# Transformer layer with paged attention, depthwise convolution, gated merge and feed-forward

A Trainium2 kernel in raw Bass, and a series of changes to it. Each change is traced through the code, then its result is given.

The kernel runs one layer over 512 prompt tokens and 64 decode tokens as five programs, one each for the sync, GpSimd, ScalarE, VectorE and TensorE queues, ordered only by hand-placed semaphores. Weights stream through a two-slot ring, are split into high and low parts by ScalarE and VectorE, and are multiplied on TensorE as three products that accumulate in PSUM. Old keys and values are paged in, compressed by 32-tap matmuls over `cc`, and used with the other branches in a loop over `UNITS` of scores, exponentials, scaling and values. A 31-tap depthwise convolution runs on VectorE for three channel tiles and on GpSimd for the fourth, followed by a layer norm, a gated merge and a feed-forward block. SBUF buffers are placed by column, so `cc`, `cprod`, `probs`, `pT`, `oh` and `ol` share space from column `I` onward, and the semaphore counts are what keep their uses apart.

## The inputs

The reference program's inputs, by name, type and shape:

~~~text
x_prompt: float32 [1, 512, 1024]
x_sample: float32 [8, 8, 1024]
cache_kv: float32 [1, 20, 128, 4, 2, 64]
state_kv_win: float32 [1, 8, 256, 2, 2, 64]
state_conv: float32 [1, 8, 30, 512]
state_ffn: float32 [1, 8, 2, 5632]
page_table: int32 [8, 2]
norm_mix_pre: float32 [1, 1024]
norm_mix_post: float32 [1, 1024]
norm_ffn_pre: float32 [1, 1024]
norm_ffn_post: float32 [1, 1024]
w_in: float32 [1, 1024, 4376]
w_phi_k: float32 [1, 2048, 64]
b_phi_k: float32 [1, 64]
w_phi_v: float32 [1, 2048, 64]
b_phi_v: float32 [1, 64]
w_attn_out: float32 [1, 512, 1024]
conv_w: float32 [1, 31, 512]
conv_b: float32 [1, 512]
conv_ln_g: float32 [1, 512]
conv_ln_b: float32 [1, 512]
w_conv_out: float32 [1, 512, 1024]
w_out: float32 [1, 1024, 1024]
w_up: float32 [1, 1024, 5632]
ffn_conv_w: float32 [1, 3, 5632]
ffn_conv_b: float32 [1, 5632]
w_down: float32 [1, 2816, 1024]
~~~

## The kernel

This version passes the check below. Parts that the changes do not touch are left out, as marked.

~~~python
from contextlib import ExitStack
import concourse.bass as bass
from concourse import mybir
F32 = mybir.dt.float32
F32R = mybir.dt.float32r
BF16 = mybir.dt.bfloat16
I32 = mybir.dt.int32
ALU = mybir.AluOpType
ACT = mybir.ActivationFunctionType
AX = mybir.AxisListType
P = 128
D = 1024
KT = D // P
SEQ = 512
DB, DT = 8, 8
NS = DB * DT
NT = SEQ + NS
TT = 5
HALF = NT // 2
PAST = 256
PAGE = 128
NPG = DB * PAST // PAGE
HEADS, KVH, G, HD = 8, 2, 4, 64
CL, CS = 32, 16
NCP = (SEQ - CL) // CS + 1
NCS = (PAST + DT - CL) // CS + 1
CC_T = SEQ + DB * PAST
NCALL = (CC_T - CL) // CS + 1
CH = 512
CT = CH // P
CW = 31
HIST = CW - 1
SB_S = HIST + DT
EXT = HIST + SEQ + DB * SB_S
FF = 2816
FT = FF // P
FW = 3
UEXT = 2 + SEQ + DB * (2 + DT)
CEXT = UEXT - 2
EPS = 1e-6
NEG = -1e30
TINY = 1e-30
OFF_KV = 512
OFF_GATE = OFF_KV + 6 * 128
OFF_GLU = OFF_GATE + 24
OFF_MRG = OFF_GLU + 2 * CH
IN_W = OFF_MRG + 2 * D
ROWS = [P] * 4 + [NS]
P_FW = 0
P_CW = P_FW + FW * 2 * FT
P_FB = P_CW + CW * CT
P_CB = P_FB + 2 * FT
P_GPRE = P_CB + CT
P_GFFN = P_GPRE + KT
P_LNG = P_GFFN + KT
P_LNB = P_LNG + CT
P_ALL = P_LNB + CT
S_GLU = 0
S_KV = S_GLU + 2 * CT
S_Q = S_KV + 6
S_GATE = S_Q + 4
S_MRG = S_GATE + 1
S_OUT = S_MRG + 3 * KT
S_UP = S_OUT + KT
S_DOWN = S_UP + 2 * FT
S_END = S_DOWN + FT
MRG_DMAS = [1, 1, 3]
S_CMP_K = S_KV + 3
S_CMP_V = S_Q + 1
S_CST = S_KV + 4
S_TOK = S_Q
SEQ_GROUPS = [(0, 3), (3, 3), (6, 2)]
def slot_dmas(s):
    if S_Q <= s < S_GATE:
        return 2
    if S_MRG <= s < S_OUT:
        return MRG_DMAS[(s - S_MRG) % 3]
    return 1
def raw_value(s):
    return 16 * sum(slot_dmas(x) for x in range(s % 2, s + 1, 2))
UNITS = [(i, r, g, c) for i in range(4) for r in range(G) for g in range(KVH) for c in (1, 2)]
UNITS += [(4 + hf, 0, g, c) for hf in range(2) for g in range(KVH) for c in (0, 1, 2)]
NU = len(UNITS)
LAST = [max(n for n, u in enumerate(UNITS) if u[0] == q) for q in range(6)]
FIRST = [min(n for n, u in enumerate(UNITS) if u[0] == q) for q in range(6)]
def width(n):
    q, _, _, c = UNITS[n]
    return (q + 1) * P if q < 4 else (DB * NCS if c == 0 else PAST + NS)
def build_layer(nc, x_prompt, x_sample, cache_kv, state_kv_win, state_conv, state_ffn, page_table,
# ... lines 90 to 95 left out
    with ctx:
        base = (nc.sbuf_base + 63) // 32 * 32
        def at(name, shape, dt, col):
            return nc.alloc_sbuf_tensor_at(name, shape, dt, offset=base + 4 * col)
        A = 0
        B = A + 2 * KT * NT
        C = B + 6 * 1024
        DD = C + 4 * NT
        E = DD + 6 * NT
        FV = E + TT * 768
        GK = FV + NPG * P
        H = GK + 2 * DB * PAST
        I = H + NPG * P
        J = I + 4096 + 2 * CC_T + 2 * 768
        K = J + CT * EXT + CT * NT
# ... lines 111 to 119 left out
        ktok = at("ktok", [P, TT, 768], F32, E)
        par_raw = at("par_raw", [P, 3, P], F32, E)
        scv = at("scv", [P, 2, CH], F32, E + 384)
        sg = at("sg", [P, NT], F32, E + 384 + 1024)
        gT = at("gT", [24, NT], F32, I + 7680)
        vwin = at("vwin", [P, NPG, P], F32, FV)
        kpast = at("kpast", [P, 2, DB * PAST], F32, GK)
        vsel = at("vsel", [P, NPG, P], F32, H)
        phi = at("phi", [P, CL, P], F32, I)
        cc = at("cc", [P, 2, CC_T], F32, I + 4096)
        page = at("page", [P, 2, 768], F32, I + 4096 + 2 * CC_T)
        cst = at("cst", [P, 3, CH], F32, I + 4096 + 2 * CC_T)
        oh = at("oh", [P, G, NT], F32R, I)
        ol = at("ol", [P, G, NT], F32R, I + G * NT)
        probs = at("probs", [P, 3, 512], F32, I + 4608)
        cprod = at("cprod", [P, 2, NT], F32, I + 4608)
        pT = at("pT", [P, 3, 512], F32, I + 6144)
        pcT = at("pcT", [NCP, 2, HEADS, P], F32, I + 7680)
        sc = at("sc", [P, HEADS, NCP], F32, I + 9728)
        se = at("se", [P, HEADS, NCP], F32, I + 9728 + 256)
        sm = at("sm", [P, HEADS, NCP], F32, I + 9728 + 512)
        ext = at("ext", [P, CT, EXT], F32, J)
        yc = at("yc", [P, CT, NT], F32, J + CT * EXT)
        lnsq = at("lnsq", [P, CT, NT], F32, DD)
        lnv = at("lnv", [P, NT], F32, DD + CT * NT)
        lnr = at("lnr", [P, NT], F32, DD + CT * NT + NT)
        ch = at("ch", [P, CT, NT], F32R, FV)
        cl = at("cl", [P, CT, NT], F32R, FV + CT * NT)
        mh = at("mh", [P, KT, NT], F32R, C)
        ml = at("ml", [P, KT, NT], F32R, C + KT * NT)
        ms = at("ms", [P, 2, 2, NT], F32, J)
# ... lines 151 to 170 left out
        def small(name, shape, dt=F32):
            cols = 1
            for d in shape[1:]:
                cols *= d
            if dt == BF16:
                cols = (cols + 1) // 2
            t = at(name, shape, dt, used[0])
            used[0] += (cols + 7) // 8 * 8
            return t
# ... lines 180 to 212 left out
        ps = ctx.enter_context(nc.psum_tensor("ps", [P, 8, 512], F32))
        pf = ps[:, :, :].rearrange("p b n -> p (b n)")
        LO = 512 - HALF
        def pair(q, a=0, b=NT, m=P):
            return pf[0:m, 1024 * q + LO + a:1024 * q + LO + b]
        def sem(name):
            return ctx.enter_context(nc.semaphore(name))
# ... lines 220 to 369 left out
        def mrg_step(b):
            return sum(MRG_DMAS[j % 3] for j in range(6) if (S_MRG + j) % 2 == b)
        def mrg_raw(j):
            return raw_value(S_MRG + j)
        def tap(c, l, part):
            w = par[:, P_CW + l * CT + c:P_CW + l * CT + c + 1]
            if part == 0:
                return w, ext[:, c, l:l + SEQ], yc[:, c, 0:SEQ]
            return (w, ext[:, c, HIST + SEQ:EXT].rearrange("p (b t) -> p b t", t=SB_S)[:, :, l:l + DT],
                    yc[:, c, SEQ:NT].rearrange("p (b t) -> p b t", t=DT))
        block = ctx.enter_context(nc.Block())
        @block.sync
        def _(sp):
# ... lines 383 to 385 left out
            def ring_free(s):
                sp.wait_ge(hi_done, s - 1)
                sp.wait_ge(lo_done, s - 1)
            def col_tile(s, v, c0, n=P):
                if s >= 2:
                    ring_free(s)
                dst = rawk[:, s % 2] if n == P else raw[:, s % 2, 0:KT * n].rearrange("p (k n) -> p k n", n=n)
                sp.dma_start(dst, v[:, :, c0:c0 + n]).then_inc(raw_in[s % 2], 16)
            for c in range(CT):
                col_tile(S_GLU + 2 * c, w_in_v, OFF_GLU + CH + c * P)
# ... lines 396 to 438 left out
            for i in range(TT):
                sp.wait_ge(y_ok, i + 1)
                dst = y_prompt[0, i * P:(i + 1) * P, :] if i < 4 else ys_v
                sp.dma_start(dst, x1[0:ROWS[i], i, :]).then_inc(y_out, 16)
            sp.wait_ge(y_out, 16 * TT)
        @block.gpsimd
        def _(pool):
            pool.dma_start(ptab[:, :], page_table.rearrange("b j -> (b j)").unsqueeze(0)).then_inc(ptab_in, 16)
            init = [0]
            def fill(t, v):
                pool.wait_ge(pool_init, init[0])
                nc.gpsimd.memset(t, v).then_inc(pool_init, 1)
                init[0] += 1
            def select(t, op, fillv, b0, pattern, cm):
                pool.wait_ge(pool_init, init[0])
                nc.gpsimd.affine_select(out=t, in_=t, compare_op=op, fill=fillv, base=b0, pattern=pattern,
                                        channel_multiplier=cm).then_inc(pool_init, 1)
                init[0] += 1
            fill(ident[:, :], 0.0)
            select(ident[:, :], ALU.not_equal, 1.0, 0, [[-1, P]], 1)
            pool.wait_ge(pool_init, init[0])
            nc.gpsimd.tensor_copy(identb[:, :], ident[:, :]).then_inc(const_ok, 1)
            pool.wait_ge(ptab_in, 16)
            def load_page(n):
                if n >= 2:
                    pool.wait_ge(past_t, n - 1)
                    pool.wait_ge(vcopy, 2 * (n - 1))
                pg = pool.value_load(ptab[0:1, n:n + 1], min_val=0, max_val=cache_kv.shape[1] - 1)
                pool.dma_start(page[:, n % 2, 0:512], cache_v[bass.ds(pg, 1)].rearrange("a t n -> (a t) n"))\
                    .then_inc(page_in[n % 2], 16)
                pool.dma_start(page[:, n % 2, 512:768], swin_v[n]).then_inc(page_in[n % 2], 16)
# ... lines 470 to 494 left out
            pool.wait_ge(pool_init, init[0])
            nc.gpsimd.memset(mean_w[:, :], 1.0 / CH).then_inc(const_ok, 1)
            def load_phi(w):
                for g in range(KVH):
                    pool.dma_start(phi[g * HD:(g + 1) * HD, :, g * HD:(g + 1) * HD],
                                   w[0].rearrange("(l h) e -> h l e", h=HD)).then_inc(phi_in, 16)
            load_phi(w_phi_k)
            for g in range(KVH):
                for q, b in enumerate((b_phi_k, b_phi_v)):
                    pool.dma_start(bphi[g * HD:(g + 1) * HD, q:q + 1], b[0].unsqueeze(1)).then_inc(bphi_in, 16)
            for n in range(NPG):
                pool.wait_ge(page_in[n % 2], 32 * (n // 2 + 1))
                nc.gpsimd.tensor_copy(vsel[:, n, :], page[:, n % 2, 384:512]).then_inc(vcopy, 1)
                nc.gpsimd.tensor_copy(vwin[:, n, :], page[:, n % 2, 640:768]).then_inc(vcopy, 1)
                if n + 2 < NPG:
                    load_page(n + 2)
            pool.dma_start(wins_v[:, 0:PAST, :], state_kv_win[0].rearrange("b t a g h -> b t (a g h)"))\
                .then_inc(win_out, 16)
            for j in range(2):
                pool.wait_ge(kv_ok, j + 1)
                nc.gpsimd.tensor_copy(cc[:, j, 0:SEQ], kvT[:, j, 0:SEQ]).then_inc(cc_ok, 1)
            pool.wait_ge(cmp_mm, 1)
            load_phi(w_phi_v)
            pool.wait_ge(hist_ok, 2 * CT)
            pool.wait_ge(glu_ok, CT)
            for l in range(CW):
                for part in range(2):
                    w, src, dst = tap(CT - 1, l, part)
                    if l == 0:
                        nc.gpsimd.tensor_scalar(dst, src, w, par[:, P_CB + CT - 1:P_CB + CT], ALU.mult, ALU.add)\
                            .then_inc(conv_3, 1)
                    else:
                        if l >= 3:
                            pool.wait_ge(conv_3, 2 * (l - 2) + part + 1)
                        prod = cprod[:, l % 2, 0:SEQ] if part == 0 \
                            else cprod[:, l % 2, SEQ:NT].rearrange("p (b t) -> p b t", t=DT)
                        nc.gpsimd.tensor_scalar(prod, src, w, None, ALU.mult).then_inc(conv_prod, 1)
                if l > 0:
                    for part in range(2):
                        dst = tap(CT - 1, l, part)[2]
                        prod = cprod[:, l % 2, 0:SEQ] if part == 0 \
                            else cprod[:, l % 2, SEQ:NT].rearrange("p (b t) -> p b t", t=DT)
                        pool.wait_ge(conv_prod, 2 * (l - 1) + part + 1)
                        pool.wait_ge(conv_3, 2 * (l - 1) + part + 1)
                        nc.gpsimd.tensor_tensor(dst, dst, prod, ALU.add).then_inc(conv_3, 1)
            for i in range(TT):
                pool.wait_ge(ktok_ok, i + 1)
                if i < 4:
                    pool.dma_start(kvp_v[i * P:(i + 1) * P, :], ktok[:, i, 0:512]).then_inc(kv_out, 16)
                    pool.dma_start(winp_v[i * P:(i + 1) * P, :], ktok[:, i, 512:768]).then_inc(kv_out, 16)
                else:
                    pool.dma_start(kvs_v, ktok[0:NS, i, 0:512]).then_inc(kv_out, 16)
                    for b in range(DB):
                        pool.dma_start(wins_v[b, PAST:PAST + DT, :], ktok[b * DT:(b + 1) * DT, i, 512:768])\
                            .then_inc(kv_out, 16)
            for n, (q, r, g, c) in enumerate(UNITS):
                pool.wait_ge(rinv_ok, n + 1)
                gate = gtok[:, q, c * HEADS + g * G + r:c * HEADS + g * G + r + 1] if q < 4 \
                    else gsel[:, q - 4, c * KVH + g:c * KVH + g + 1]
                w = probs[:, n % 3, 0:width(n)]
                nc.gpsimd.tensor_scalar(w, w, rinv[:, n:n + 1], gate, ALU.mult, ALU.mult).then_inc(scaled, 1)
            with pool.Fori(0, KT // 2) as i:
                for j in range(2):
                    pool.wait_ge(m_ok, 2 * i + j)
                    pool.wait_ge(m_mul, 4 * i + 2 * j + 2)
                    nc.gpsimd.tensor_tensor(msum[:, j, :], ms[:, j, 0, :], ms[:, j, 1, :], ALU.add)\
                        .then_inc(m_sum, 1)
            pool.wait_ge(m_ok, KT)
            for i in range(TT):
                src = x_prompt[0, i * P:(i + 1) * P, :] if i < 4 else xs_v
                pool.dma_start(x1[0:ROWS[i], i, :], src).then_inc(x1_in, 16)
            pool.wait_ge(slot_used, S_OUT)
            pool.dma_start(sf[:, :], state_ffn[0].rearrange("b t f -> (b t) f")).then_inc(sf_in, 16)
# ... lines 568 to 589 left out
        def _(act):
# ... lines 591 to 602 left out
            def hi(s):
                act.wait_ge(raw_in[s % 2], raw_value(s))
                if s >= 2:
                    act.wait_ge(slot_used, s - 1)
                n = KT * 24 if s == S_GATE else 1024
                nc.scalar.copy(wh[:, s % 2, 0:n], raw[:, s % 2, 0:n]).then_inc(hi_done, 1)
            for t in range(TT + 1):
# ... lines 610 to 614 left out
                if t >= 1:
                    m = ROWS[t - 1]
                    act.wait_ge(rs_step, 2 * t)
                    nc.scalar.activation(rstd[0:m, t - 1:t], ss[0:m, t - 1:t], ACT.Sqrt).then_inc(rs_ok, 1)
            hi(0)
            hi(1)
            act.wait_ge(par_ok, 2)
            act.wait_ge(sq_done, TT)
            for k in range(KT):
                act.wait_ge(z_full, k + 1)
                nc.scalar.activation(zh[:, k, :], pf[:, 1024 * (k % 2):1024 * (k % 2) + NT], ACT.Copy,
                                     scale=par[:, P_GPRE + k:P_GPRE + k + 1]).then_inc(zhi_ok, 1)
            def cmp_bias(j):
                dst = (kcmp, vcmpT)[j]
                act.wait_ge(cmp_mm, j + 1)
                nc.scalar.activation(dst[:, 0:NCP], ps[:, 4 + j, 0:NCP], ACT.Identity, bias=bphi[:, j:j + 1])\
                    .then_inc(cmp_ok, 1)
                nc.scalar.activation(
                    dst[:, NCP:].rearrange("p (b n) -> p b n", n=NCS),
                    ps[:, 4 + j, SEQ // CS:SEQ // CS + DB * PAST // CS].rearrange("p (b n) -> p b n", b=DB)[:, :, 0:NCS],
                    ACT.Identity, bias=bphi[:, j:j + 1]).then_inc(cmp_ok, 1)
            def state_rows_out():
                act.wait_ge(vcopy, 2 * NPG)
                act.wait_ge(cst_t, 1)
                nc.scalar.copy(cst[96:96 + HIST, 2, :], ps[0:HIST, 5, :]).then_inc(cst_ok, 1)
                for q, (_, nb) in enumerate(SEQ_GROUPS):
                    act.wait_ge(cst_t, q + 2)
                    nc.scalar.copy(cst[0:nb * SB_S, q, :], ps[0:nb * SB_S, 5 + (q + 1) % 3, :]).then_inc(cst_ok, 1)
                act.wait_ge(cst_ok, 4)
                act.dma_start(conv_prompt[0, 0], cst[96:96 + HIST, 2, :]).then_inc(cst_out, 16)
                for b in range(DB):
                    r0 = (b % 3) * SB_S + DT
                    act.dma_start(conv_sample[0, b], cst[r0:r0 + HIST, b // 3, :]).then_inc(cst_out, 16)
            def kv_rows(i):
                act.wait_ge(ktok_t, i + 1)
                nc.scalar.copy(ktok[0:ROWS[i], i, :], pf[0:ROWS[i], 6 * 512:6 * 512 + 768]).then_inc(ktok_ok, 1)
            for s in range(S_MRG):
                hi(s + 2)
                e = s
                if s < S_KV:
                    if s % 2 == 0:
                        act.wait_ge(glu_p, s // 2)
                        act.wait_ge(glu_ok, s // 2)
                        nc.scalar.activation(sg[:, :], pair(e % 2), ACT.Sigmoid).then_inc(sg_ok, 1)
                elif s < S_Q:
                    nc.scalar.copy(kvT[:, s - S_KV, :], pair(e % 2)).then_inc(kv_ok, 1)
                elif s < S_GATE:
                    nc.scalar.mul(qT[:, s - S_Q, :], pair(e % 2), HD ** -0.5).then_inc(q_ok, 1)
                else:
                    nc.scalar.activation(gT[:, :], pair(e % 2, m=24), ACT.Sigmoid).then_inc(gt_ok, 1)
                if s == S_CMP_K + 1:
                    act.wait_ge(bphi_in, 64)
                    cmp_bias(0)
                if s == S_CMP_V + 1:
                    cmp_bias(1)
                if s == S_CST:
                    state_rows_out()
                if s >= S_TOK and s < S_GATE:
                    kv_rows(s - S_TOK)
                if s == S_GATE - 1:
                    kv_rows(TT - 1)
                    act.wait_ge(vc_t, 1)
                    nc.scalar.copy(vcp[:, :], ps[0:NCP, 4, 0:P]).then_inc(vc_ok, 1)
                    nc.scalar.copy(vcs[:, :], ps[0:DB * NCS, 4, P:2 * P]).then_inc(vc_ok, 1)
            act.wait_ge(q_ok, G)
            nc.scalar.copy(qs[:, :, :].rearrange("p h (b r t) -> p (h b) r t", r=G, t=DT),
                           qT[:, :, SEQ:NT].rearrange("p r (b t) -> p b r t", t=DT)).then_inc(qs_ok, 1)
            act.wait_ge(mid_t, 1)
            nc.scalar.copy(gtok[:, 0:4, :], ps[:, 5, 0:96].rearrange("p (i c) -> p i c", c=24)).then_inc(gtok_ok, 1)
            nc.scalar.copy(gtok[0:NS, 4, :], ps[0:NS, 5, 96:120]).then_inc(gtok_ok, 1)
            def cmp_exp(i):
                act.wait_ge(ce_in, i + 1)
                if i >= 1:
                    act.wait_ge(pc_ok, i)
                nc.scalar.activation(se[:, :, :], sc[:, :, :], ACT.Exp).then_inc(ce_ok, 1)
            act.wait_ge(cst_out, 16 * (1 + DB))
            cmp_exp(0)
            act.wait_ge(conv_3, 2 * CW)
            for n in range(NU + 4):
                if n < NU:
                    act.wait_ge(nmax_ok, n + 1)
                    if n >= 3:
                        act.wait_ge(pt_full, n - 2)
                    nc.scalar.activation(probs[:, n % 3, 0:width(n)], ps[:, n % 3, 0:width(n)], ACT.Exp,
                                         bias=nmax[:, n:n + 1], accum_out=esum[:, n:n + 1]).then_inc(exp_ok, 1)
                for i in range(1, 4):
                    if n == FIRST[i] - 6:
                        cmp_exp(i)
                for q in range(6):
                    if n == LAST[q] + 3:
                        act.wait_ge(pv_done, LAST[q] + 1)
                        if q < 4:
                            nc.scalar.copy(oh[:, :, q * P:(q + 1) * P],
                                           ps[:, 5 + q % 2, :].rearrange("p (r t) -> p r t", r=G)).then_inc(oh_ok, 1)
                        else:
                            t0 = SEQ + (q - 4) * (NS // 2)
                            nc.scalar.copy(oh[:, :, t0:t0 + NS // 2].rearrange("p r (b t) -> p b r t", t=DT),
                                           ps[:, 5 + q % 2, 0:P].rearrange("p (b r t) -> p b r t", r=G, t=DT))\
                                .then_inc(oh_ok, 1)
            for c in range(CT):
                act.wait_ge(ln_xc, c + 1)
                nc.scalar.activation(lnsq[:, c, :], yc[:, c, :], ACT.Square).then_inc(ln_sq, 1)
            act.wait_ge(ln_step, 2)
            nc.scalar.activation(lnr[:, :], lnv[:, :], ACT.Sqrt).then_inc(ln_rs, 1)
            act.wait_ge(ln_var, 1)
            for c in range(CT):
                act.wait_ge(ln_xn, c + 1)
                nc.scalar.activation(lnsq[:, c, :], yc[:, c, :], ACT.Silu, bias=par[:, P_LNB + c:P_LNB + c + 1],
                                     scale=par[:, P_LNG + c:P_LNG + c + 1]).then_inc(silu_ok, 1)
            with act.Fori(0, KT // 2) as i:
                for j in range(6):
                    b = (S_MRG + j) % 2
                    act.wait_ge(raw_in[b], 16 * mrg_step(b) * i + mrg_raw(j + 2))
                    act.wait_ge(slot_used, 6 * i + (S_MRG + j + 1))
                    nc.scalar.copy(wh[:, b, :], raw[:, b, :]).then_inc(hi_done, 1)
                    if j % 3 < 2:
                        act.wait_ge(m_sum, 2 * i + j // 3)
                        nc.scalar.activation(ms[:, j // 3, j % 3, :], pair(j % 3), ACT.Sigmoid).then_inc(m_sig, 1)
            for kc in range(KT // 2):
                hi(S_OUT + kc + 2)
            def square(i, half, s_end, junk_i, done):
                if half == 1 and i < TT - 1:
                    act.wait_ge(o_tile if s_end == S_UP else d_tile, i + 1)
                else:
                    act.wait_ge(slot_used, s_end)
                m = ROWS[i]
                nc.scalar.activation(junk_i[0:m], ps[0:m, (half * TT + i) % 8, :], ACT.Square,
                                     accum_out=ssh[0:m, half, i:i + 1]).then_inc(done, 1)
            for i in range(TT):
# ... lines 744 to 746 left out
            for t in range(TT + 2):
                if t < TT:
                    square(t, 1, S_UP, junk[:, t, 512:1024], o_sq)
                    act.wait_ge(rs2_step, 2 * t + 2)
                    m = ROWS[t]
                    nc.scalar.activation(rstd[0:m, t:t + 1], ss[0:m, t:t + 1], ACT.Sqrt).then_inc(rs2, 1)
                if 1 <= t <= TT:
                    i, m = t - 1, ROWS[t - 1]
# ... lines 755 to 758 left out
                if t >= 2:
                    i, m = t - 2, ROWS[t - 2]
                    act.wait_ge(rs3_step, 2 * i + 2)
                    nc.scalar.activation(rstd[0:m, i:i + 1], ss[0:m, i:i + 1], ACT.Sqrt).then_inc(rs3, 1)
                    if i % 2 == 0:
                        act.wait_ge(rs3, i + 1)
# ... lines 765 to 767 left out
            for k in range(KT):
                act.wait_ge(z2_full, k + 1)
                nc.scalar.activation(zh[:, k, :], pf[:, 1024 * (k % 2):1024 * (k % 2) + NT], ACT.Copy,
                                     scale=par[:, P_GFFN + k:P_GFFN + k + 1]).then_inc(z2_hi, 1)
            act.wait_ge(u_pad, 1)
            with act.Fori(0, FT) as i:
# ... lines 774 to 791 left out
            for half in range(2):
                for i in range(TT):
                    jk = junk2[:, i, half * 512:(half + 1) * 512] if i < 4 else junk3[:, half * 512:(half + 1) * 512]
                    square(i, half, S_DOWN + (half + 1) * (FT // 2), jk, d_sq)
                    if half == 1:
                        act.wait_ge(rs4_step, 2 * i + 2)
                        m = ROWS[i]
                        nc.scalar.activation(rstd[0:m, i:i + 1], ss[0:m, i:i + 1], ACT.Sqrt).then_inc(rs4, 1)
                if half == 0:
                    for kc in range(FT // 2, FT - 2):
                        hi(S_DOWN + kc + 2)
        @block.vector
        def _(dve):
            def lo(s):
                dve.wait_ge(hi_done, s + 1)
                n = KT * 24 if s == S_GATE else 1024
                nc.vector.tensor_tensor(wl[:, s % 2, 0:n], raw[:, s % 2, 0:n], wh[:, s % 2, 0:n].bitcast(F32),
                                        ALU.subtract).then_inc(lo_done, 1)
# ... lines 810 to 823 left out
            dve.wait_ge(par_t, 1)
            nc.vector.tensor_copy(par[:, 0:2 * P], ps[:, 6, 0:2 * P]).then_inc(par_ok, 1)
            nc.vector.tensor_copy(par[:, 2 * P:P_ALL], ps[:, 6, 2 * P:P_ALL]).then_inc(par_ok, 1)
            for hf in range(2):
                dve.wait_ge(scv_t, hf + 1)
                for c in range(CT):
                    b0 = HIST + SEQ + 4 * hf * SB_S
                    nc.vector.tensor_copy(
                        ext[:, c, b0:b0 + 4 * SB_S].rearrange("p (b t) -> p b t", t=SB_S)[:, :, 0:HIST],
                        ps[:, 4 + hf, c * 120:(c + 1) * 120].rearrange("p (b t) -> p b t", t=HIST)).then_inc(hist_ok, 1)
            for k in range(KT):
                dve.wait_ge(zhi_ok, k + 1)
# ... lines 836 to 840 left out
            def past(n):
                dve.wait_ge(past_t, n + 1)
                bk = 4 + n % 4
                nc.vector.tensor_copy(cc[:, :, SEQ + n * P:SEQ + (n + 1) * P],
                                      ps[:, bk, 0:256].rearrange("p (j t) -> p j t", j=2)).then_inc(past_ev, 1)
                nc.vector.tensor_copy(kpast[:, :, n * P:(n + 1) * P],
                                      ps[:, bk, 256:512].rearrange("p (j t) -> p j t", j=2)).then_inc(past_ev, 1)
            def conv_taps(done, tiles, l0, l1):
                for l in range(l0, l1):
                    for part in range(2):
                        for n, c in enumerate(tiles):
                            w, src, dst = tap(c, l, part)
                            if l == 0:
                                if part == 0 and n == 0:
                                    dve.wait_ge(hist_ok, 2 * CT)
                                    dve.wait_ge(ext0, 1)
                                    dve.wait_ge(glu_p, tiles[-1] + 1)
                                    dve.wait_ge(glu_ok, tiles[-1] + 1)
                                nc.vector.tensor_scalar(dst, src, w, par[:, P_CB + c:P_CB + c + 1], ALU.mult,
                                                        ALU.add).then_inc(done, 1)
                            else:
                                dve.wait_ge(done, (2 * (l - 1) + part) * len(tiles) + n + 1)
                                nc.vector.scalar_tensor_tensor(dst, src, w, dst, ALU.mult, ALU.add)\
                                    .then_inc(done, 1)
            for s in range(S_MRG):
                lo(s + 2)
                e = s
                if s < S_KV:
                    past(2 * s)
                    past(2 * s + 1)
                    if s % 2:
# ... lines 872 to 874 left out
                        nc.vector.tensor_tensor(ext[:, c, HIST:HIST + SEQ], sg[:, 0:SEQ], pair(e % 2, 0, SEQ),
                                                ALU.mult).then_inc(glu_p, 1)
                        nc.vector.tensor_tensor(
                            ext[:, c, HIST + SEQ:EXT].rearrange("p (b t) -> p b t", t=SB_S)[:, :, HIST:SB_S],
                            sg[:, SEQ:NT].rearrange("p (b t) -> p b t", t=DT),
                            pair(e % 2, SEQ, NT).rearrange("p (b t) -> p b t", t=DT), ALU.mult)\
                            .then_inc(glu_ok, 1)
                for done, tiles in ((conv_01, (0, 1)), (conv_2, (2,))):
                    s0 = S_GLU + 2 * (tiles[-1] + 1)
# ... lines 884 to 886 left out
            def link(ins):
                cstep[0] += 1
                ins.then_inc(cs_step, 1)
                dve.wait_ge(cs_step, cstep[0])
            def cmp_soft(i):
                dve.wait_ge(cs_full, i + 1)
                link(nc.vector.tensor_tensor(
                    sc[:, :, :], ps[:, 7, 0:HEADS * 32].rearrange("p (h n) -> p h n", n=32)[:, :, 0:NCP],
                    cneg[:, i, :].unsqueeze(1).broadcast_to([P, HEADS, NCP]), ALU.add))
                link(nc.vector.tensor_reduce(cmax[:, :], sc[:, :, :], AX.X, ALU.max))
                nc.vector.tensor_tensor(sc[:, :, :], sc[:, :, :],
                                        cmax[:, :].unsqueeze(2).broadcast_to([P, HEADS, NCP]),
                                        ALU.subtract).then_inc(ce_in, 1)
# ... lines 900 to 912 left out
            def cmp_turn(i, hf):
                dve.wait_ge(pct_full, 2 * i + hf + 1)
                if i >= 2:
                    dve.wait_ge(pv_done, LAST[i - 2] + 1)
                nc.vector.tensor_copy(pcT[:, i % 2, 4 * hf:4 * hf + 4, :].rearrange("p h t -> p (h t)"),
                                      ps[0:NCP, 7, :]).then_inc(pct_ok, 1)
# ... lines 919 to 981 left out
            for c in range(CT):
                nc.vector.tensor_tensor(yc[:, c, :], yc[:, c, :], pair(0), ALU.subtract).then_inc(ln_xc, 1)
            dve.wait_ge(ln_var, 1)
            nc.vector.tensor_scalar(lnv[:, :], pair(1), EPS, None, ALU.add).then_inc(ln_step, 1)
            dve.wait_ge(ln_step, 1)
            nc.vector.reciprocal(lnv[:, :], lnv[:, :]).then_inc(ln_step, 1)
            dve.wait_ge(ln_rs, 1)
            dve.wait_ge(ln_sq, CT)
            dve.wait_ge(ln_xc, CT)
            for c in range(CT):
                nc.vector.tensor_tensor(yc[:, c, :], yc[:, c, :], lnr[:, :], ALU.mult).then_inc(ln_xn, 1)
            for c in range(CT):
                dve.wait_ge(silu_ok, c + 1)
                nc.vector.tensor_copy(ch[:, c, :], lnsq[:, c, :]).then_inc(c_step, 1)
                dve.wait_ge(c_step, 2 * c + 1)
                nc.vector.tensor_tensor(cl[:, c, :], lnsq[:, c, :], ch[:, c, :].bitcast(F32), ALU.subtract)\
# ... lines 998 to 1024 left out
            def gained(i, half, sq, out, gain, done):
                dve.wait_ge(sq, half * TT + i + 1)
                m = ROWS[i]
                cols = slice(half * 512, (half + 1) * 512)
                nc.vector.tensor_tensor(out[0:m, i, cols], ps[0:m, (half * TT + i) % 8, :], gain[0:m, cols],
                                        ALU.mult).then_inc(done, 1)
            def first_half(sq, pre):
                dve.wait_ge(sq, TT)
                nc.vector.tensor_scalar(ssh[:, 0, 0:4], ssh[:, 0, 0:4], 1.0 / D, EPS, ALU.mult, ALU.add)\
                    .then_inc(pre, 1)
                nc.vector.tensor_scalar(ssh[0:NS, 0, 4:5], ssh[0:NS, 0, 4:5], 1.0 / D, EPS, ALU.mult, ALU.add)\
                    .then_inc(pre, 1)
            def mean_square(i, sq, pre, step):
                m = ROWS[i]
                dve.wait_ge(sq, TT + i + 1)
                dve.wait_ge(pre, 2)
                nc.vector.scalar_tensor_tensor(ss[0:m, i:i + 1], ssh[0:m, 1, i:i + 1], 1.0 / D, ssh[0:m, 0, i:i + 1],
                                               ALU.mult, ALU.add).then_inc(step, 1)
                dve.wait_ge(step, 2 * i + 1)
                nc.vector.reciprocal(ss[0:m, i:i + 1], ss[0:m, i:i + 1]).then_inc(step, 1)
            def add_normed(i, src, rs, ev, ok):
                m = ROWS[i]
                dve.wait_ge(rs, i + 1)
                dve.wait_ge(ev, TT + i + 1)
                nc.vector.scalar_tensor_tensor(x1[0:m, i, :], src[0:m, i, :], rstd[0:m, i:i + 1], x1[0:m, i, :],
                                               ALU.mult, ALU.add).then_inc(ok, 1)
            dve.wait_ge(gp_in, 16)
            for i in range(TT):
# ... lines 1053 to 1086 left out
            with dve.Fori(0, FT) as i:
                for j in range(2):
# ... lines 1089 to 1095 left out
                    nc.vector.tensor_scalar(hist[:, :, 0:2],
                                            sfT[:, bass.ds(t, 1), :].rearrange("p o (b t) -> p (o b) t", t=2),
                                            1.0, None, ALU.mult).then_inc(u_hist, 1)
                    dve.wait_ge(u_ev[j], 2 * i + 2)
                    nc.vector.tensor_scalar(ulast[:, bass.ds(t, 1), 0:2], u[:, j:j + 1, SEQ:SEQ + 2], 1.0, None,
                                            ALU.mult).then_inc(u_kept, 1)
                    nc.vector.tensor_scalar(
                        ulast[:, bass.ds(t, 1), 2:18].rearrange("p o (b t) -> p (o b) t", t=2),
                        hist[:, :, DT:DT + 2], 1.0, None, ALU.mult).then_inc(u_kept, 1)
                    if j == 0:
                        dve.wait_ge(h_mul, 2 * i)
                    dve.wait_ge(u_hist, 2 * i + j + 1)
                    nc.vector.tensor_scalar(cv[:, j, :], u[:, j, 0:CEXT], par[:, bass.ds(t + P_FW, 1)],
                                            par[:, bass.ds(t + P_FB, 1)], ALU.mult, ALU.add).then_inc(cv_step, 1)
                    for l in (1, 2):
                        dve.wait_ge(cv_step, 6 * i + 3 * j + l)
                        nc.vector.scalar_tensor_tensor(cv[:, j, :], u[:, j, l:l + CEXT],
                                                       par[:, bass.ds(t + P_FW + l * 2 * FT, 1)],
                                                       cv[:, j, :], ALU.mult, ALU.add).then_inc(cv_step, 1)
                dve.wait_ge(h_mul, 2 * i + 2)
                nc.vector.tensor_scalar(hh[:, bass.ds(i, 1), :], hs[:, :].unsqueeze(1), 1.0, None, ALU.mult)\
# ... lines 1117 to 1136 left out
        def _(pe):
            def three(out, a, b, start, stop):
                (ah, al), (bh, bl) = a, b
                nc.tensor.matmul(out, ah, bh, start=start, stop=False)
                nc.tensor.matmul(out, ah, bl, start=False, stop=False)
                return nc.tensor.matmul(out, al, bh, start=False, stop=stop)
            def tile(q, slot, k0, kn, src, m=P, view=None):
                for h in range(2):
                    cols = slice(h * HALF, (h + 1) * HALF)
                    for k in range(kn):
                        if view is None:
                            w = (whk[:, slot, k0 + k, :], wlk[:, slot, k0 + k, :])
                        else:
                            w = (view[0][:, k, :], view[1][:, k, :])
                        last = three(pair(q, h * HALF, (h + 1) * HALF, m), w,
                                     (src[0][:, k, cols], src[1][:, k, cols]), k == 0, k == kn - 1)
                return last
# ... lines 1154 to 1160 left out
            for hf in range(2):
# ... lines 1162 to 1164 left out
                mm.then_inc(scv_t, 1)
            def turn_x(src, full, taken):
                for k in range(KT):
                    if k >= 2:
                        pe.wait_ge(taken, k - 1)
                    for i in range(TT):
                        c0 = 1024 * (k % 2) + i * P
                        mm = nc.tensor.transpose(pf[:, c0:c0 + ROWS[i]], src[0:ROWS[i], i, k * P:(k + 1) * P],
                                                 ident[0:ROWS[i], 0:ROWS[i]])
                    mm.then_inc(full, 1)
                pe.wait_ge(taken, KT)
            pe.wait_ge(xn_ok, TT)
            turn_x(x, z_full, z_ok)
            def past(n):
                pe.wait_ge(page_in[n % 2], 32 * (n // 2 + 1))
                if n == 0:
                    pe.wait_ge(hist_ok, 2 * CT)
                    pe.wait_ge(par_ok, 2)
                if n >= 4:
                    pe.wait_ge(past_ev, 2 * (n - 3))
                for j, c0 in enumerate((0, 128, 256, 512)):
                    mm = nc.tensor.transpose(ps[:, 4 + n % 4, j * P:(j + 1) * P], page[:, n % 2, c0:c0 + P],
                                             ident[:, :])
                mm.then_inc(past_t, 1)
            def compress(j):
                pe.wait_ge(phi_in, 32 * (j + 1))
                pe.wait_ge(cc_ok, j + 1)
                pe.wait_ge(past_ev, 2 * NPG)
                for t in range(CL):
                    mm = nc.tensor.matmul(ps[:, 4 + j, 0:NCALL], phi[:, t, :],
                                          cc[:, j, t:t + CS * (NCALL - 1) + 1:CS],
                                          start=(t == 0), stop=(t == CL - 1))
                mm.then_inc(cmp_mm, 1)
# ... lines 1198 to 1209 left out
            def kv_rows(i):
                if i == 0:
                    pe.wait_ge(kv_ok, 6)
                    pe.wait_ge(cst_ok, 4)
                else:
                    pe.wait_ge(ktok_ok, i)
                for j in range(6):
                    c0 = 6 * 512 + j * P
                    mm = nc.tensor.transpose(pf[0:ROWS[i], c0:c0 + P], kvT[:, j, i * P:i * P + ROWS[i]], ident[:, :])
                mm.then_inc(ktok_t, 1)
            z = (zh, zl)
            for s in range(S_MRG):
                pe.wait_ge(lo_done, s + 1)
                if s >= 2:
# ... lines 1224 to 1226 left out
                    elif t < S_KV:
                        pe.wait_ge(glu_p, t // 2 + 1)
                        pe.wait_ge(glu_ok, t // 2 + 1)
                    elif t < S_Q:
                        pe.wait_ge(kv_ok, t - S_KV + 1)
                    else:
                        pe.wait_ge(q_ok, t - S_Q + 1)
# ... lines 1234 to 1273 left out
            def cmp_turn(i, hf):
                if hf == 0:
                    pe.wait_ge(pc_ok, i + 1)
                else:
                    pe.wait_ge(pct_ok, 2 * i + 1)
                for h in range(4):
                    mm = nc.tensor.transpose(ps[0:NCP, 7, h * P:(h + 1) * P], sm[:, 4 * hf + h, :], ident[:, :])
                mm.then_inc(pct_full, 1)
# ... lines 1282 to 1369 left out
            for n in range(NU + 3):
                if n < NU:
                    scores(n)
                if 2 <= n < NU + 2:
                    turn(n - 2)
                if n >= 3:
                    values(n - 3)
                for i in range(4):
                    if n == FIRST[i] - 8:
                        cmp_scores(i)
                    if n == (FIRST[i] - 3 if i else 1):
                        cmp_turn(i, 0)
                    if n == (FIRST[i] - 1 if i else 2):
                        cmp_turn(i, 1)
            pe.wait_ge(conv_01, 4 * CW)
            pe.wait_ge(conv_2, 2 * CW)
            pe.wait_ge(conv_3, 2 * CW)
            pe.wait_ge(exp_ok, NU)
            pe.wait_ge(pt_ok, NU)
            for q, (src, done) in enumerate(((yc, ln_mean), (lnsq, ln_var))):
                if q == 1:
                    pe.wait_ge(ln_sq, CT)
                for h in range(2):
                    for c in range(CT):
                        mm = nc.tensor.matmul(pair(q, h * HALF, (h + 1) * HALF), mean_w[:, :],
                                              src[:, c, h * HALF:(h + 1) * HALF], start=(c == 0), stop=(c == CT - 1))
                mm.then_inc(done, 1)
            pe.wait_ge(ln_step, 1)
            pe.wait_ge(c_step, 2 * CT)
            pe.wait_ge(ol_ok, 6)
            with pe.Fori(0, KT // 2) as i:
                for j in range(6):
# ... lines 1402 to 1432 left out
            def ffn_history(half, kc):
                if half == 0 or kc > 0:
                    return
                pe.wait_ge(sf_in, 16)
                pe.wait_ge(o_ev, TT)
                pe.wait_ge(o_sq, TT)
                for t in range(2 * FT):
                    mm = nc.tensor.transpose(pf[:, 1024 + 16 * t:1024 + 16 * (t + 1)], sf[:, t * P:(t + 1) * P],
                                             ident[0:16, 0:16])
                mm.then_inc(sf_t, 1)
# ... lines 1443 to 1454 left out
            def last_rows(half, kc):
                if half or kc > 5:
                    return
                pe.wait_ge(u_kept, 4 * FT)
                for q in range(2 * kc, min(2 * kc + 2, 11)):
                    if q >= 3:
                        pe.wait_ge(ul_ev, q - 2)
                    for t in range(4):
                        mm = nc.tensor.transpose(ps[0:18, 5 + q % 3, t * P:(t + 1) * P], ulast[:, 4 * q + t, :],
                                                 ident[:, :])
                    mm.then_inc(ul_t, 1)
# ... lines 1466 to 1468 left out
_INS = ["x_prompt", "x_sample", "cache_kv", "state_kv_win", "state_conv", "state_ffn", "page_table",
# ... lines 1470 to 1472 left out
_OUTS = [(1, SEQ, D), (DB, DT, D), (1, 1, SEQ, 4, KVH, HD), (1, DB, DT, 4, KVH, HD), (1, 1, SEQ, 2, KVH, HD),
         (1, DB, PAST + DT, 2, KVH, HD), (1, 1, HIST, CH), (1, DB, HIST, CH), (1, 1, FW - 1, 2 * FF),
         (1, DB, FW - 1, 2 * FF)]
def kernel(**inputs):
# ... lines 1477 to 1482 left out
    for name in _INS:
        a = _np.ascontiguousarray(inputs[name])
        arrays[f"in_{name}_dram"] = a
        args.append(nc.dram_tensor(f"in_{name}_dram", a.shape, _mybir.dt.from_np(a.dtype), kind="ExternalInput").ap())
    for i, shape in enumerate(_OUTS):
        args.append(nc.dram_tensor(f"out_{i}_dram", shape, _mybir.dt.float32, kind="ExternalOutput").ap())
# ... lines 1489 to 1492 left out
~~~

## The check

Each version is built for the chip and then run in the instruction-level simulator with its race detector on. The run must end, and the outputs must be finite and agree with the reference within bounds. A version can fail by a data race (a PSUM bank conflict among them), a semaphore race, a deadlock, NaN or inf, wrong values, a read of memory that it has not written, or a refusal by the build. The simulator fills memory that was never written with NaN and refuses most reads of bytes that still belong to an earlier tile.

## Change 1, to the kernel above

~~~diff
--- before.py
+++ after.py
@@ -132,7 +132,7 @@
         oh = at("oh", [P, G, NT], F32R, I)
         ol = at("ol", [P, G, NT], F32R, I + G * NT)
         probs = at("probs", [P, 3, 512], F32, I + 4608)
-        cprod = at("cprod", [P, 2, NT], F32, I + 4608)
+        cprod = at("cprod", [P, 4, NT], F32, I + 4096)
         pT = at("pT", [P, 3, 512], F32, I + 6144)
         pcT = at("pcT", [NCP, 2, HEADS, P], F32, I + 7680)
         sc = at("sc", [P, HEADS, NCP], F32, I + 9728)
@@ -648,6 +648,23 @@
             def kv_rows(i):
                 act.wait_ge(ktok_t, i + 1)
                 nc.scalar.copy(ktok[0:ROWS[i], i, :], pf[0:ROWS[i], 6 * 512:6 * 512 + 768]).then_inc(ktok_ok, 1)
+            def conv_products(l0, l1):
+                for l in range(l0, l1):
+                    if l == 0:
+                        act.wait_ge(hist_ok, 2 * CT)
+                        act.wait_ge(glu_p, CT)
+                        act.wait_ge(glu_ok, CT)
+                    if l >= 5:
+                        act.wait_ge(conv_3, l - 4)
+                    for part in range(2):
+                        w, src, dst = tap(CT - 1, l, part)
+                        if l == 0:
+                            nc.scalar.activation(dst, src, ACT.Identity, bias=par[:, P_CB + CT - 1:P_CB + CT],
+                                                 scale=w).then_inc(conv_prod, 1)
+                            continue
+                        prod = cprod[:, l % 4, 0:SEQ] if part == 0 \
+                            else cprod[:, l % 4, SEQ:NT].rearrange("p (b t) -> p b t", t=DT)
+                        nc.scalar.activation(prod, src, ACT.Copy, scale=w).then_inc(conv_prod, 1)
             for s in range(S_MRG):
                 hi(s + 2)
                 e = s
~~~

This change gives `cprod` four slots instead of two, moves its start from `I + 4608` to `I + 4096`, and defines `conv_products` in the ScalarE block. Two things are to be checked: whether every other buffer that shares the columns of the new `cprod` is ordered against its accesses by a semaphore, and whether the increments of `conv_prod` and `conv_3` still match the counts that GpSimd waits for.

GpSimd indexes `cprod` with `l % 2`, and the diff defines the new name `conv_products` without a call. The columns touched are therefore I + 4096 to I + 5248. Sharing them, of the placements printed, are `cc[:, 0]` (I + 4096 to I + 6656), the last 512 columns of `ol`, and `probs` from I + 4608; `phi` ends at I + 4096. `compress(0)` raises `cmp_mm` on its last matmul, and the Trainium skill's page "TensorE: Matmul & The Clock Gate" has matmuls complete in program order. GpSimd passes `pool.wait_ge(cmp_mm, 1)` before any product. Writes to `probs` stand behind `act.wait_ge(conv_3, 2 * CW)`, and `ol` is the low part of the attention output formed from `probs`.

Taps 0 to 30 raise `conv_3` twice each, 62 in all, which is `2 * CW`. Taps 1 to 30 raise `conv_prod` 60 times, and the last add waits for 2 * 29 + 2 = 60. A product at `l >= 3` waits for increment `2 * (l - 2) + part + 1`, the add that last read its slot. Every count is reached.

Verdict: it passes the check.

Result: the version passed the check.

## Change 2, on top of change 1

~~~diff
--- before.py
+++ after.py
@@ -65,7 +65,7 @@
 S_DOWN = S_UP + 2 * FT
 S_END = S_DOWN + FT
 MRG_DMAS = [1, 1, 3]
-S_CMP_K = S_KV + 3
+S_CMP_K = S_KV + 1
 S_CMP_V = S_Q + 1
 S_CST = S_KV + 4
 S_TOK = S_Q
@@ -515,28 +515,12 @@
                 nc.gpsimd.tensor_copy(cc[:, j, 0:SEQ], kvT[:, j, 0:SEQ]).then_inc(cc_ok, 1)
             pool.wait_ge(cmp_mm, 1)
             load_phi(w_phi_v)
-            pool.wait_ge(hist_ok, 2 * CT)
-            pool.wait_ge(glu_ok, CT)
-            for l in range(CW):
-                for part in range(2):
-                    w, src, dst = tap(CT - 1, l, part)
-                    if l == 0:
-                        nc.gpsimd.tensor_scalar(dst, src, w, par[:, P_CB + CT - 1:P_CB + CT], ALU.mult, ALU.add)\
-                            .then_inc(conv_3, 1)
-                    else:
-                        if l >= 3:
-                            pool.wait_ge(conv_3, 2 * (l - 2) + part + 1)
-                        prod = cprod[:, l % 2, 0:SEQ] if part == 0 \
-                            else cprod[:, l % 2, SEQ:NT].rearrange("p (b t) -> p b t", t=DT)
-                        nc.gpsimd.tensor_scalar(prod, src, w, None, ALU.mult).then_inc(conv_prod, 1)
-                if l > 0:
-                    for part in range(2):
-                        dst = tap(CT - 1, l, part)[2]
-                        prod = cprod[:, l % 2, 0:SEQ] if part == 0 \
-                            else cprod[:, l % 2, SEQ:NT].rearrange("p (b t) -> p b t", t=DT)
-                        pool.wait_ge(conv_prod, 2 * (l - 1) + part + 1)
-                        pool.wait_ge(conv_3, 2 * (l - 1) + part + 1)
-                        nc.gpsimd.tensor_tensor(dst, dst, prod, ALU.add).then_inc(conv_3, 1)
+            for l in range(1, CW):
+                pool.wait_ge(conv_prod, 2 * (l + 1))
+                if l > 1:
+                    pool.wait_ge(conv_3, l - 1)
+                nc.gpsimd.tensor_tensor(yc[:, CT - 1, :], yc[:, CT - 1, :], cprod[:, l % 4, :], ALU.add)\
+                    .then_inc(conv_3, 1)
             for i in range(TT):
                 pool.wait_ge(ktok_ok, i + 1)
                 if i < 4:
@@ -684,6 +668,9 @@
                     cmp_bias(0)
                 if s == S_CMP_V + 1:
                     cmp_bias(1)
+                if s > S_CMP_K:
+                    n = S_GATE - S_CMP_K
+                    conv_products(CW * (s - S_CMP_K - 1) // n, CW * (s - S_CMP_K) // n)
                 if s == S_CST:
                     state_rows_out()
                 if s >= S_TOK and s < S_GATE:
@@ -706,7 +693,7 @@
                 nc.scalar.activation(se[:, :, :], sc[:, :, :], ACT.Exp).then_inc(ce_ok, 1)
             act.wait_ge(cst_out, 16 * (1 + DB))
             cmp_exp(0)
-            act.wait_ge(conv_3, 2 * CW)
+            act.wait_ge(conv_3, CW - 1)
             for n in range(NU + 4):
                 if n < NU:
                     act.wait_ge(nmax_ok, n + 1)
@@ -728,16 +715,6 @@
                             nc.scalar.copy(oh[:, :, t0:t0 + NS // 2].rearrange("p r (b t) -> p b r t", t=DT),
                                            ps[:, 5 + q % 2, 0:P].rearrange("p (b r t) -> p b r t", r=G, t=DT))\
                                 .then_inc(oh_ok, 1)
-            for c in range(CT):
-                act.wait_ge(ln_xc, c + 1)
-                nc.scalar.activation(lnsq[:, c, :], yc[:, c, :], ACT.Square).then_inc(ln_sq, 1)
-            act.wait_ge(ln_step, 2)
-            nc.scalar.activation(lnr[:, :], lnv[:, :], ACT.Sqrt).then_inc(ln_rs, 1)
-            act.wait_ge(ln_var, 1)
-            for c in range(CT):
-                act.wait_ge(ln_xn, c + 1)
-                nc.scalar.activation(lnsq[:, c, :], yc[:, c, :], ACT.Silu, bias=par[:, P_LNB + c:P_LNB + c + 1],
-                                     scale=par[:, P_LNG + c:P_LNG + c + 1]).then_inc(silu_ok, 1)
             with act.Fori(0, KT // 2) as i:
                 for j in range(6):
                     b = (S_MRG + j) % 2
@@ -1400,7 +1377,7 @@
                         cmp_turn(i, 1)
             pe.wait_ge(conv_01, 4 * CW)
             pe.wait_ge(conv_2, 2 * CW)
-            pe.wait_ge(conv_3, 2 * CW)
+            pe.wait_ge(conv_3, CW - 1)
             pe.wait_ge(exp_ok, NU)
             pe.wait_ge(pt_ok, NU)
             for q, (src, done) in enumerate(((yc, ln_mean), (lnsq, ln_var))):
~~~

This change compresses the keys earlier, moves the last tile's tap products to `conv_products` on ScalarE, leaves GpSimd one add per tap, and removes ScalarE's layer-norm block. Two things are to be checked: whether `conv_products` writes `cprod` only after `compress(0)` has read `cc[:, 0]`, and whether every wait on `ln_sq`, `ln_rs` and `silu_ok` is met by increments in the new program.

`S_KV` is 8, so `S_CMP_K` becomes 9 and `conv_products` is first called at s = 10. Earlier in that iteration `cmp_bias(0)` runs `act.wait_ge(cmp_mm, j + 1)` with j = 0, and `compress(0)` raises `cmp_mm` on the last of its 32 matmuls over `cc[:, 0]`. The products write after those reads.

The removed block held the `CT` = 4 squares that raised `ln_sq`, the square root that raised `ln_rs` and the four activations that raised `silu_ok`. TensorE issues the `ln_mean` matmuls, then stops at `pe.wait_ge(ln_sq, CT)` with a count of 0. VectorE subtracts the mean and stops at `dve.wait_ge(ln_var, 1)`, which TensorE raises only past that wait. ScalarE enters the merge loop and waits for `slot_used` at 20, which needs TensorE to use step 19 in its own merge loop, further on. GpSimd waits there for `m_mul`. No engine can move.

VectorE's waits on `ln_rs` and `silu_ok` have lost their increments too, but they stand behind `ln_var` and are not reached.

Verdict: it deadlocks.

Result: the version deadlocked.

~~~text
DeadlockException: Deadlock detected!
simulate(): machine quiescent with 41 timeline(s) still parked — deadlock:
  core 0 I-1096: parked on SemWait { wait: SyncWait { sync_type: semaphore, id: 192, ant_name: Some("m_mul"), wait_mode: sem_ge_reg, wait_value: None, wait_reg: Some("Pool_tmp_1093") }, receive_overhead_ns: 35 }
  core 0 I-1098: parked on DeviceAcquire { device: Engine { engine: Pool, component: WAIT_STAGE }, role: OTHER, parts: DeviceParts { mask: 65535, mode: 0 } }
  core 0 I-1677: parked on SemWait { wait: SyncWait { sync_type: semaphore, id: 104, ant_name: Some("slot_used"), wait_mode: sem_ge_reg, wait_value: None, wait_reg: Some("Activation_tmp_1674") }, receive_overhead_ns: 8 }
[cut]
~~~

## Change 3, on top of change 1

~~~diff
--- before.py
+++ after.py
@@ -65,7 +65,7 @@
 S_DOWN = S_UP + 2 * FT
 S_END = S_DOWN + FT
 MRG_DMAS = [1, 1, 3]
-S_CMP_K = S_KV + 3
+S_CMP_K = S_KV + 1
 S_CMP_V = S_Q + 1
 S_CST = S_KV + 4
 S_TOK = S_Q
@@ -515,28 +515,12 @@
                 nc.gpsimd.tensor_copy(cc[:, j, 0:SEQ], kvT[:, j, 0:SEQ]).then_inc(cc_ok, 1)
             pool.wait_ge(cmp_mm, 1)
             load_phi(w_phi_v)
-            pool.wait_ge(hist_ok, 2 * CT)
-            pool.wait_ge(glu_ok, CT)
-            for l in range(CW):
-                for part in range(2):
-                    w, src, dst = tap(CT - 1, l, part)
-                    if l == 0:
-                        nc.gpsimd.tensor_scalar(dst, src, w, par[:, P_CB + CT - 1:P_CB + CT], ALU.mult, ALU.add)\
-                            .then_inc(conv_3, 1)
-                    else:
-                        if l >= 3:
-                            pool.wait_ge(conv_3, 2 * (l - 2) + part + 1)
-                        prod = cprod[:, l % 2, 0:SEQ] if part == 0 \
-                            else cprod[:, l % 2, SEQ:NT].rearrange("p (b t) -> p b t", t=DT)
-                        nc.gpsimd.tensor_scalar(prod, src, w, None, ALU.mult).then_inc(conv_prod, 1)
-                if l > 0:
-                    for part in range(2):
-                        dst = tap(CT - 1, l, part)[2]
-                        prod = cprod[:, l % 2, 0:SEQ] if part == 0 \
-                            else cprod[:, l % 2, SEQ:NT].rearrange("p (b t) -> p b t", t=DT)
-                        pool.wait_ge(conv_prod, 2 * (l - 1) + part + 1)
-                        pool.wait_ge(conv_3, 2 * (l - 1) + part + 1)
-                        nc.gpsimd.tensor_tensor(dst, dst, prod, ALU.add).then_inc(conv_3, 1)
+            for l in range(1, CW):
+                pool.wait_ge(conv_prod, 2 * (l + 1))
+                if l > 1:
+                    pool.wait_ge(conv_3, l - 1)
+                nc.gpsimd.tensor_tensor(yc[:, CT - 1, :], yc[:, CT - 1, :], cprod[:, l % 4, :], ALU.add)\
+                    .then_inc(conv_3, 1)
             for i in range(TT):
                 pool.wait_ge(ktok_ok, i + 1)
                 if i < 4:
@@ -684,6 +668,9 @@
                     cmp_bias(0)
                 if s == S_CMP_V + 1:
                     cmp_bias(1)
+                if s > S_CMP_K:
+                    n = S_GATE - S_CMP_K
+                    conv_products(CW * (s - S_CMP_K - 1) // n, CW * (s - S_CMP_K) // n)
                 if s == S_CST:
                     state_rows_out()
                 if s >= S_TOK and s < S_GATE:
@@ -706,7 +693,7 @@
                 nc.scalar.activation(se[:, :, :], sc[:, :, :], ACT.Exp).then_inc(ce_ok, 1)
             act.wait_ge(cst_out, 16 * (1 + DB))
             cmp_exp(0)
-            act.wait_ge(conv_3, 2 * CW)
+            act.wait_ge(conv_3, CW - 1)
             for n in range(NU + 4):
                 if n < NU:
                     act.wait_ge(nmax_ok, n + 1)
@@ -1400,7 +1387,7 @@
                         cmp_turn(i, 1)
             pe.wait_ge(conv_01, 4 * CW)
             pe.wait_ge(conv_2, 2 * CW)
-            pe.wait_ge(conv_3, 2 * CW)
+            pe.wait_ge(conv_3, CW - 1)
             pe.wait_ge(exp_ok, NU)
             pe.wait_ge(pt_ok, NU)
             for q, (src, done) in enumerate(((yc, ln_mean), (lnsq, ln_var))):
~~~

This change compresses the keys earlier, moves the last tile's tap products to `conv_products` on ScalarE, and leaves GpSimd one full-width add per tap, counted once in `conv_3`. Two things are to be checked: whether `cprod` is written only after `compress(0)` has read `cc[:, 0]` and the slot's previous add is done, and whether the waits on `conv_prod` and `conv_3` can all be met without a cycle.

`conv_products` is called for s = 10 to 18, with taps 0 to 2 first and 27 to 30 last. At s = 10 `cmp_bias(0)` stands ahead of it with `act.wait_ge(cmp_mm, j + 1)`, so `compress(0)` has read `cc[:, 0]` before `cprod` covers it. Slot `l % 4` was last read by the add of tap l - 4. That add is number l - 4, each add waits for the previous one, and a product at `l >= 5` waits with `act.wait_ge(conv_3, l - 4)`. Tap 4 takes slot 0, which tap 0 left alone because it writes `yc`.

Each tap raises `conv_prod` twice, 62 in all. The add of tap l waits for `2 * (l + 1)`, the products through tap l, since ScalarE's queue is strict FIFO (the Trainium skill, "PSUM — Partial Sum Buffer"). Of GpSimd's adds, a product at `l >= 5` needs none later than the one four taps back, whose own products were issued earlier, so no cycle forms. `conv_3` ends at 30, equal to `CW - 1`, which ScalarE awaits before it writes `probs`, from which `pT` and `ol` over the same columns are formed, and TensorE before `ln_mean`.

Verdict: it passes the check.

Result: the version passed the check.

## Change 4, to the kernel above

~~~diff
--- before.py
+++ after.py
@@ -1383,7 +1383,7 @@
                         cmp_turn(i, 1)
             pe.wait_ge(conv_01, 4 * CW)
             pe.wait_ge(conv_2, 2 * CW)
-            pe.wait_ge(conv_3, 2 * CW)
+            pe.wait_ge(conv_3, CW - 1)
             pe.wait_ge(exp_ok, NU)
             pe.wait_ge(pt_ok, NU)
             for q, (src, done) in enumerate(((yc, ln_mean), (lnsq, ln_var))):
~~~

This change lowers TensorE's wait on `conv_3` ahead of the layer-norm mean from `2 * CW` to `CW - 1`. Two things are to be checked: whether the last GpSimd add into `yc[:, CT - 1, :]` is ordered before the `ln_mean` matmuls read it, and whether ScalarE's wait on `conv_3` comes before all the increments of `exp_ok` that TensorE waits for.

Tap 0 raises `conv_3` twice and each of the 30 later taps raises it twice, so the last add into `yc[:, CT - 1, :]` belongs to a total of 62. A wait for `CW - 1` = 30 can be met by taps 0 to 14 alone, with 32 adds of taps 15 to 30 outstanding. That line no longer orders the read by itself. TensorE still has `pe.wait_ge(exp_ok, NU)` to pass between it and the first `ln_mean` matmul.

`UNITS` has 4 * 4 * 2 * 2 = 64 entries plus 2 * 2 * 3 = 12, so `NU` is 76. ScalarE's loop raises `exp_ok` once for each `n < NU`, 76 times. All of these exponentials follow `act.wait_ge(conv_3, 2 * CW)` in ScalarE's program, and the diff leaves that line at 62. The first exponential therefore starts only after all 62 increments, and a count of 76 in `exp_ok` carries that order to TensorE. The matmuls read a finished `yc[:, CT - 1, :]`.

Verdict: it passes the check.

Result: the version passed the check.

## Change 5, on top of change 3

~~~diff
--- before.py
+++ after.py
@@ -1387,7 +1387,7 @@
                         cmp_turn(i, 1)
             pe.wait_ge(conv_01, 4 * CW)
             pe.wait_ge(conv_2, 2 * CW)
-            pe.wait_ge(conv_3, CW - 1)
+            pe.wait_ge(conv_3, 2 * CW)
             pe.wait_ge(exp_ok, NU)
             pe.wait_ge(pt_ok, NU)
             for q, (src, done) in enumerate(((yc, ln_mean), (lnsq, ln_var))):
~~~

This change raises TensorE's wait on `conv_3` ahead of the layer-norm mean from `CW - 1` to `2 * CW`. Two things are to be checked: whether the `ln_mean` matmuls read `yc[:, CT - 1, :]` only after GpSimd's last add, and whether the increments of `conv_3` over the whole run reach the count that TensorE waits for.

The `ln_mean` matmuls follow `pe.wait_ge(conv_3, 2 * CW)` in TensorE's program, so they could read `yc[:, CT - 1, :]` only after 62 increments. GpSimd's last add is that of tap 30. No early read is possible, and the remaining matter is whether 62 is ever counted.

In the version it starts from, GpSimd's loop is `for l in range(1, CW)`, and each trip raises `conv_3` once by its single full-width add: 30 increments. Tap 0 and all products are on ScalarE in `conv_products`, and these raise `conv_prod`. The count stops at 30, and TensorE, asking for 62, stays at its wait.

The `ln_mean` matmuls are then not issued. VectorE's subtraction of `pair(0)`, which raises `ln_xc`, needs the mean they write, so ScalarE stays at `act.wait_ge(ln_xc, c + 1)` after its loop over `UNITS`. GpSimd has left its adds behind and waits for `m_mul` in the merge, whose matmuls lie beyond TensorE's wait. Nothing is left that raises `conv_3`.

Verdict: it deadlocks.

Result: the version deadlocked.

~~~text
DeadlockException: Deadlock detected!
simulate(): machine quiescent with 18 timeline(s) still parked — deadlock:
  core 0 I-1096: parked on SemWait { wait: SyncWait { sync_type: semaphore, id: 192, ant_name: Some("m_mul"), wait_mode: sem_ge_reg, wait_value: None, wait_reg: Some("Pool_tmp_1093") }, receive_overhead_ns: 35 }
  core 0 I-1098: parked on DeviceAcquire { device: Engine { engine: Pool, component: WAIT_STAGE }, role: OTHER, parts: DeviceParts { mask: 65535, mode: 0 } }
  core 0 I-1663: parked on SemWait { wait: SyncWait { sync_type: semaphore, id: 182, ant_name: Some("ln_xc"), wait_mode: sem_ge_imm, wait_value: Some(1), wait_reg: None }, receive_overhead_ns: 8 }
  core 0 I-1665: parked on DeviceAcquire { device: Engine { engine: Activation, component: WAIT_STAGE }, role: OTHER, parts: DeviceParts { mask: 65535, mode: 0 } }
[cut]
~~~

## Change 6, on top of change 3

~~~diff
--- before.py
+++ after.py
@@ -693,7 +693,7 @@
                 nc.scalar.activation(se[:, :, :], sc[:, :, :], ACT.Exp).then_inc(ce_ok, 1)
             act.wait_ge(cst_out, 16 * (1 + DB))
             cmp_exp(0)
-            act.wait_ge(conv_3, CW - 1)
+            act.wait_ge(conv_3, 2 * CW)
             for n in range(NU + 4):
                 if n < NU:
                     act.wait_ge(nmax_ok, n + 1)
~~~

This change raises ScalarE's wait on `conv_3` ahead of the loop over `UNITS` from `CW - 1` to `2 * CW`. Two things are to be checked: whether the increments of `conv_3` over the whole run reach the count that ScalarE waits for, and whether the first exponentials write `probs` only after GpSimd's last read of the `cprod` columns beneath it.

In the version it starts from, GpSimd adds once per tap in `for l in range(1, CW)`, which is 30 trips, and each add raises `conv_3` by one. ScalarE's products, tap 0 included, raise `conv_prod`. So `conv_3` finishes at 30, while `act.wait_ge(conv_3, 2 * CW)` asks for 62.

The order over `probs` is not what gives way. The exponentials stand behind that wait, and the last add reading `cprod` is increment 30, so no write could come early; the write simply never comes.

ScalarE is held just after `cmp_exp(0)`, before the first exponential of the loop over `UNITS`, and `exp_ok` stays at 0. GpSimd, its adds finished, goes on to its own loop over `UNITS`, where it would scale `probs` that nobody fills, so `scaled` is not raised. TensorE cannot turn unscaled probabilities into values and cannot pass `pe.wait_ge(exp_ok, NU)`, which wants 76. No remaining instruction raises `conv_3`, so ScalarE's wait has no end.

Verdict: it deadlocks.

Result: the version deadlocked.

~~~text
DeadlockException: Deadlock detected!
simulate(): machine quiescent with 47 timeline(s) still parked — deadlock:
  core 0 I-1416: parked on SemWait { wait: SyncWait { sync_type: semaphore, id: 139, ant_name: Some("conv_3"), wait_mode: sem_ge_imm, wait_value: Some(62), wait_reg: None }, receive_overhead_ns: 4 }
  core 0 I-2572: parked on SemWait { wait: SyncWait { sync_type: semaphore, id: 164, ant_name: Some("exp_ok"), wait_mode: sem_ge_imm, wait_value: Some(1), wait_reg: None }, receive_overhead_ns: 7 }
  core 0 I-2574: parked on DeviceAcquire { device: Engine { engine: DVE, component: WAIT_STAGE }, role: OTHER, parts: DeviceParts { mask: 65535, mode: 0 } }
  core 0 I-2576: parked on DeviceAcquire { device: Engine { engine: DVE, component: WAIT_STAGE }, role: OTHER, parts: DeviceParts { mask: 65535, mode: 0 } }
[cut]
~~~
